# Start-up of the two feed-forward blocks: split first loads, warm-up matmuls, earlier weight loads, and derived constants computed through a rotating tile

A Trainium2 kernel in Tile, reviewed for correctness before it was run.

## The reference

~~~python
import jax
import jax.numpy as jnp
from jax import lax
import numpy as np
D_MODEL = 1024
BATCH = 1
SEQ = 1024
DEPTH = 1
HEAD_DIM = 64
BRANCH_WIDTH = 256
N_BRANCH = 4
HG_HEADS = 4
HG_CHUNK = 16
LB_FLOOR = 1e-30
RET_HEADS = 4
RET_CHUNK = 64
ATT_HEADS = 4
ATT_KV_HEADS = 2
ATT_GROUP = ATT_HEADS // ATT_KV_HEADS
WINDOW = 128
ATT_BLOCK = 128
MASK_VALUE = -1e30
LRU_WIDTH = 256
LRU_BLOCKS = 4
LRU_BLOCK_DIM = LRU_WIDTH // LRU_BLOCKS
CONV_WIDTH = 4
LRU_C = 8.0
D_FF = 2816
EPS = 1e-6
IN_SIZES = (
    BRANCH_WIDTH, BRANCH_WIDTH, BRANCH_WIDTH, BRANCH_WIDTH,
    BRANCH_WIDTH, BRANCH_WIDTH, BRANCH_WIDTH, BRANCH_WIDTH,
    ATT_HEADS * HEAD_DIM, ATT_KV_HEADS * HEAD_DIM, ATT_KV_HEADS * HEAD_DIM,
    LRU_WIDTH, LRU_WIDTH,
    N_BRANCH * D_MODEL,
)
D_IN = sum(IN_SIZES)
kernel_name = "hybrid_hgrn2_retnet_swa_rglru_macaron"
def _rmsnorm(x, w):
    xf = x.astype(jnp.float32)
    y = xf * lax.rsqrt(jnp.mean(xf * xf, axis=-1, keepdims=True) + EPS)
    return (y * w.astype(jnp.float32)).astype(x.dtype)
def _swiglu(x, wg, wu, wd):
    return (jax.nn.silu(x @ wg) * (x @ wu)) @ wd
def _split_cols(t, sizes):
    out, start = [], 0
    for s in sizes:
        out.append(t[..., start:start + s])
        start += s
    return out
def _to_chunks(t, n_heads, chunk):
    B, T, _ = t.shape
    return t.reshape(B, T // chunk, chunk, n_heads, -1).transpose(0, 3, 1, 2, 4)
def _from_chunks(o):
    B, H, N, C, d = o.shape
    return o.transpose(0, 2, 3, 1, 4).reshape(B, N * C, H * d)
def _chunk_state_scan(decay, dS):
    def step(S, inp):
        dec, ds = inp
        return dec[..., None] * S + ds, S
    S0 = jnp.zeros_like(dS[:, :, 0])
    _, S_start = lax.scan(step, S0, (jnp.moveaxis(decay, 2, 0), jnp.moveaxis(dS, 2, 0)))
    return jnp.moveaxis(S_start, 0, 2)
def _hgrn2(q, f_pre, i, g, lb, out_w):
    B, T, _ = q.shape
    H, d, C = HG_HEADS, HEAD_DIM, HG_CHUNK
    dtype = q.dtype
    z = f_pre.astype(jnp.float32)
    lb = lb.astype(jnp.float32)
    log_f = jnp.logaddexp(jnp.log(jnp.maximum(lb, LB_FLOOR)), jnp.log1p(-lb) + jax.nn.log_sigmoid(z))
    k = (1.0 - lb) * jax.nn.sigmoid(-z)
    qc = _to_chunks(q.astype(jnp.float32), H, C)
    kc = _to_chunks(k, H, C)
    vc = _to_chunks(i.astype(jnp.float32), H, C)
    b = jnp.cumsum(_to_chunks(log_f, H, C), axis=3)
    b_ref = b[:, :, :, C // 2:C // 2 + 1]
    qt = qc * jnp.exp(b - b_ref)
    kt = kc * jnp.exp(b_ref - b)
    causal = jnp.tril(jnp.ones((C, C), dtype=bool))
    att = jnp.where(causal, jnp.einsum('bhntk,bhnsk->bhnts', qt, kt), 0.0)
    o = jnp.einsum('bhnts,bhnsv->bhntv', att, vc)
    b_last = b[:, :, :, -1:]
    dS = jnp.einsum('bhnsk,bhnsv->bhnkv', kc * jnp.exp(b_last - b), vc)
    S_start = _chunk_state_scan(jnp.exp(b_last[:, :, :, 0]), dS)
    o = o + jnp.einsum('bhntk,bhnkv->bhntv', qc * jnp.exp(b), S_start)
    o = _from_chunks(o).reshape(B, T, H, d)
    o = _rmsnorm(o, out_w.reshape(H, d)) * jax.nn.sigmoid(g.astype(jnp.float32)).reshape(B, T, H, d)
    return o.reshape(B, T, H * d).astype(dtype)
def _retention(q, k, v, g, gn_w, gn_b):
    B, T, _ = q.shape
    H, d, C = RET_HEADS, HEAD_DIM, RET_CHUNK
    N = T // C
    dtype = q.dtype
    log_gamma = jnp.log1p(-jnp.exp2(-5.0 - jnp.arange(H, dtype=jnp.float32)))
    qc = _to_chunks(q.astype(jnp.float32), H, C) * d ** -0.5
    kc = _to_chunks(k.astype(jnp.float32), H, C)
    vc = _to_chunks(v.astype(jnp.float32), H, C)
    pos = jnp.arange(C, dtype=jnp.float32)
    rel = pos[:, None] - pos[None, :]
    decay = jnp.where(rel >= 0, jnp.exp(log_gamma[:, None, None] * jnp.maximum(rel, 0.0)), 0.0)
    att = jnp.einsum('bhntk,bhnsk->bhnts', qc, kc) * decay[None, :, None]
    o = jnp.einsum('bhnts,bhnsv->bhntv', att, vc)
    lg = log_gamma[None, :, None, None, None]
    dS = jnp.einsum('bhnsk,bhnsv->bhnkv', kc * jnp.exp(lg * (C - 1.0 - pos)[:, None]), vc)
    chunk_decay = jnp.broadcast_to(jnp.exp(log_gamma * C)[None, :, None, None], (B, H, N, d))
    S_start = _chunk_state_scan(chunk_decay, dS)
    o = o + jnp.einsum('bhntk,bhnkv->bhntv', qc * jnp.exp(lg * (pos + 1.0)[:, None]), S_start)
    o = _from_chunks(o).reshape(B, T, H, d)
    mu = jnp.mean(o, axis=-1, keepdims=True)
    var = jnp.mean(jnp.square(o - mu), axis=-1, keepdims=True)
    o = (o - mu) * lax.rsqrt(var + EPS) * gn_w.astype(jnp.float32).reshape(H, d) + gn_b.astype(jnp.float32).reshape(H, d)
    o = o * jax.nn.silu(g.astype(jnp.float32)).reshape(B, T, H, d)
    return o.reshape(B, T, H * d).astype(dtype)
def _swa(q, k, v, qn_w, kn_w, sinks):
    B, T, _ = q.shape
    Q, KV, G, d = ATT_BLOCK, ATT_KV_HEADS, ATT_GROUP, HEAD_DIM
    N = T // Q
    dtype = q.dtype
    q = _rmsnorm(q.reshape(B, T, KV, G, d), qn_w).astype(jnp.float32)
    k = _rmsnorm(k.reshape(B, T, KV, d), kn_w).astype(jnp.float32)
    v = v.reshape(B, T, KV, d).astype(jnp.float32)
    qb = q.reshape(B, N, Q, KV, G, d)
    def with_prev(t):
        tb = t.reshape(B, N, Q, KV, d)
        prev = jnp.concatenate([jnp.zeros_like(tb[:, :1]), tb[:, :-1]], axis=1)
        return jnp.concatenate([prev, tb], axis=2)
    kw, vw = with_prev(k), with_prev(v)
    s = jnp.einsum('bnqkgd,bnskd->bnkgqs', qb, kw) * d ** -0.5
    dist = jnp.arange(Q)[:, None] + Q - jnp.arange(2 * Q)[None, :]
    valid = (dist >= 0) & (dist < WINDOW)
    valid = valid[None] & ((jnp.arange(N)[:, None, None] > 0) | (jnp.arange(2 * Q)[None, None, :] >= Q))
    slopes = jnp.exp2(-8.0 * jnp.arange(1, ATT_HEADS + 1, dtype=jnp.float32) / ATT_HEADS).reshape(KV, G, 1, 1)
    s = s - slopes * dist.astype(jnp.float32)
    s = jnp.where(valid[None, :, None, None], s, MASK_VALUE)
    sink = jnp.broadcast_to(sinks.astype(jnp.float32).reshape(1, 1, KV, G, 1, 1), s.shape[:-1] + (1,))
    p = jax.nn.softmax(jnp.concatenate([s, sink], axis=-1), axis=-1)[..., :-1]
    o = jnp.einsum('bnkgqs,bnskd->bnqkgd', p, vw)
    return o.reshape(B, T, KV * G * d).astype(dtype)
def _rglru(xb, gb, conv_w, conv_b, wa, ba, wx, bx, lam):
    B, T, W = xb.shape
    dtype = xb.dtype
    xf = xb.astype(jnp.float32)
    xp = jnp.pad(xf, ((0, 0), (CONV_WIDTH - 1, 0), (0, 0)))
    xc = conv_b.astype(jnp.float32)
    for j in range(CONV_WIDTH):
        xc = xc + xp[:, j:j + T] * conv_w[j].astype(jnp.float32)
    xr = xc.reshape(B, T, LRU_BLOCKS, LRU_BLOCK_DIM)
    r = jax.nn.sigmoid(jnp.einsum('btnc,nce->btne', xr, wa.astype(jnp.float32)).reshape(B, T, W) + ba.astype(jnp.float32))
    i = jax.nn.sigmoid(jnp.einsum('btnc,nce->btne', xr, wx.astype(jnp.float32)).reshape(B, T, W) + bx.astype(jnp.float32))
    log_a = -LRU_C * r * jax.nn.softplus(-lam.astype(jnp.float32))
    a = jnp.exp(log_a)
    u = jnp.sqrt(-jnp.expm1(2.0 * log_a)) * (i * xc)
    def combine(left, right):
        a_l, b_l = left
        a_r, b_r = right
        return a_l * a_r, a_r * b_l + b_r
    _, h = lax.associative_scan(combine, (a, u), axis=1)
    y = h * jax.nn.gelu(gb.astype(jnp.float32))
    return y.astype(dtype)
def setup_inputs(seed: int = 0) -> dict:
    key = jax.random.key(seed)
    kit = iter(jax.random.split(key, 40))
    L, D, F, W, bd = DEPTH, D_MODEL, D_FF, BRANCH_WIDTH, LRU_BLOCK_DIM
    def normal(shape, scale):
        return scale * jax.random.normal(next(kit), shape, jnp.float32)
    def gain(shape):
        return 1.0 + normal(shape, 0.02)
    x = normal((BATCH, SEQ, D), 1.0)
    ffn1_norm = gain((L, D))
    ffn1_wg = normal((L, D, F), D ** -0.5)
    ffn1_wu = normal((L, D, F), D ** -0.5)
    ffn1_wd = normal((L, F, D), F ** -0.5)
    mix_norm = gain((L, D))
    w_in = normal((L, D, D_IN), D ** -0.5)
    gate_bias = normal((L, N_BRANCH, D), 0.02)
    hgrn_lb_logits = normal((L, W), 0.5)
    hgrn_out_norm = gain((L, W))
    ret_gn_w = gain((L, W))
    ret_gn_b = normal((L, W), 0.02)
    attn_q_norm = gain((L, HEAD_DIM))
    attn_k_norm = gain((L, HEAD_DIM))
    attn_sinks = normal((L, ATT_HEADS), 1.0)
    lru_conv_w = normal((L, CONV_WIDTH, LRU_WIDTH), CONV_WIDTH ** -0.5)
    lru_conv_b = normal((L, LRU_WIDTH), 0.02)
    lru_wa = normal((L, LRU_BLOCKS, bd, bd), bd ** -0.5)
    lru_ba = normal((L, LRU_WIDTH), 0.02)
    lru_wx = normal((L, LRU_BLOCKS, bd, bd), bd ** -0.5)
    lru_bx = normal((L, LRU_WIDTH), 0.02)
    u = jax.random.uniform(next(kit), (L, LRU_WIDTH), jnp.float32, 0.9, 0.999)
    a0 = u ** (1.0 / LRU_C)
    lru_lambda = jnp.log(a0) - jnp.log1p(-a0)
    w_branch = normal((L, N_BRANCH, W, D), W ** -0.5)
    w_out = normal((L, D, D), D ** -0.5)
    ffn2_norm = gain((L, D))
    ffn2_wg = normal((L, D, F), D ** -0.5)
    ffn2_wu = normal((L, D, F), D ** -0.5)
    ffn2_wd = normal((L, F, D), F ** -0.5)
    return {
        "x": x, "ffn1_norm": ffn1_norm, "ffn1_wg": ffn1_wg, "ffn1_wu": ffn1_wu, "ffn1_wd": ffn1_wd,
        "mix_norm": mix_norm, "w_in": w_in, "gate_bias": gate_bias,
        "hgrn_lb_logits": hgrn_lb_logits, "hgrn_out_norm": hgrn_out_norm,
        "ret_gn_w": ret_gn_w, "ret_gn_b": ret_gn_b,
        "attn_q_norm": attn_q_norm, "attn_k_norm": attn_k_norm, "attn_sinks": attn_sinks,
        "lru_conv_w": lru_conv_w, "lru_conv_b": lru_conv_b, "lru_wa": lru_wa, "lru_ba": lru_ba,
        "lru_wx": lru_wx, "lru_bx": lru_bx, "lru_lambda": lru_lambda,
        "w_branch": w_branch, "w_out": w_out,
        "ffn2_norm": ffn2_norm, "ffn2_wg": ffn2_wg, "ffn2_wu": ffn2_wu, "ffn2_wd": ffn2_wd,
    }
def reference(x, ffn1_norm, ffn1_wg, ffn1_wu, ffn1_wd, mix_norm, w_in, gate_bias,
              hgrn_lb_logits, hgrn_out_norm, ret_gn_w, ret_gn_b,
              attn_q_norm, attn_k_norm, attn_sinks,
              lru_conv_w, lru_conv_b, lru_wa, lru_ba, lru_wx, lru_bx, lru_lambda,
              w_branch, w_out, ffn2_norm, ffn2_wg, ffn2_wu, ffn2_wd):
    B, T, D = x.shape
    lb_p = jax.nn.softmax(hgrn_lb_logits.astype(jnp.float32), axis=0)
    lower_bounds = jnp.cumsum(lb_p, axis=0) - lb_p[0:1]
    for l in range(DEPTH):
        x = x + 0.5 * _swiglu(_rmsnorm(x, ffn1_norm[l]), ffn1_wg[l], ffn1_wu[l], ffn1_wd[l])
        h = _rmsnorm(x, mix_norm[l])
        proj = h @ w_in[l]
        (hq, hf, hi, hg, rq, rk, rv, rg, aq, ak, av, lx, lg, gate_pre) = _split_cols(proj, IN_SIZES)
        y_a = _hgrn2(hq, hf, hi, hg, lower_bounds[l], hgrn_out_norm[l])
        y_b = _retention(rq, rk, rv, rg, ret_gn_w[l], ret_gn_b[l])
        y_c = _swa(aq, ak, av, attn_q_norm[l], attn_k_norm[l], attn_sinks[l])
        y_d = _rglru(lx, lg, lru_conv_w[l], lru_conv_b[l], lru_wa[l], lru_ba[l],
                     lru_wx[l], lru_bx[l], lru_lambda[l])
        gates = jax.nn.sigmoid(gate_pre.astype(jnp.float32).reshape(B, T, N_BRANCH, D)
                               + gate_bias[l].astype(jnp.float32)).astype(x.dtype)
        merged = gates[:, :, 0] * (y_a @ w_branch[l, 0])
        merged = merged + gates[:, :, 1] * (y_b @ w_branch[l, 1])
        merged = merged + gates[:, :, 2] * (y_c @ w_branch[l, 2])
        merged = merged + gates[:, :, 3] * (y_d @ w_branch[l, 3])
        x = x + merged @ w_out[l]
        x = x + 0.5 * _swiglu(_rmsnorm(x, ffn2_norm[l]), ffn2_wg[l], ffn2_wu[l], ffn2_wd[l])
    return x
_first_inputs = setup_inputs
def setup_inputs(seed=0):
    import zlib
    import numpy as np
    out = dict(_first_inputs(seed))
    spreads = {}
    factors = {'ffn1_norm': 5.033,
     'mix_norm': 2.952,
     'gate_bias': 8.0,
     'hgrn_out_norm': 200.0,
     'ret_gn_w': 79.666,
     'ret_gn_b': 80.597,
     'attn_q_norm': 158.66,
     'attn_k_norm': 132.356,
     'attn_sinks': 200.0,
     'lru_ba': 190.273,
     'lru_bx': 177.969,
     'ffn2_norm': 32.869,
     'lru_conv_b': 15.038}
    for name, (base, spread) in spreads.items():
        noise = np.random.default_rng([zlib.crc32(name.encode()), seed]).standard_normal(out[name].shape)
        drawn = base * np.exp(spread * noise) if base else spread * noise
        out[name] = jnp.asarray(drawn.astype(out[name].dtype))
    for name, factor in factors.items():
        out[name] = (out[name] * factor).astype(out[name].dtype)
    return out
_narrow_inputs = setup_inputs
def setup_inputs(seed=0):
    out = dict(_narrow_inputs(seed))
    wider = {'hgrn_out_norm': 3.66,
     'attn_q_norm': 12.0,
     'attn_k_norm': 12.0,
     'attn_sinks': 12.0,
     'lru_ba': 3.19,
     'lru_wx': 3.46,
     'lru_lambda': 3.65}
    for name, times in wider.items():
        mean = out[name].mean()
        out[name] = (mean + times * (out[name] - mean)).astype(out[name].dtype)
    return out
_drawn_inputs = setup_inputs
def setup_inputs(seed=0):
    import zlib
    import numpy as np
    out = dict(_drawn_inputs(seed))
    spreads = {}
    factors = {'attn_q_norm': 22.035,
     'attn_k_norm': 19.795,
     'lru_conv_b': 3.346,
     'lru_wa': 2.67,
     'lru_bx': 5.872,
     'lru_wx': 2.955}
    for name, (base, spread) in spreads.items():
        noise = np.random.default_rng([zlib.crc32(name.encode()), seed]).standard_normal(out[name].shape)
        drawn = base * np.exp(spread * noise) if base else spread * noise
        out[name] = jnp.asarray(drawn.astype(out[name].dtype))
    for name, factor in factors.items():
        out[name] = (out[name] * factor).astype(out[name].dtype)
    return out
~~~

## The kernel before

This version passed the check below.

Parts that the change does not touch are left out, as marked.

~~~python
import math
from contextlib import ExitStack
import numpy as np
import concourse.bass as bass
import concourse.tile as tile
from concourse import mybir
from concourse._compat import with_exitstack
F32 = mybir.dt.float32
F32R = mybir.dt.float32r
I32 = mybir.dt.int32
AF = mybir.ActivationFunctionType
ALU = mybir.AluOpType
AX = mybir.AxisListType
P = 128
T = 1024
D = 1024
F = 2816
NF = F // P
NK = D // P
TH = 512
TQ = 256
EPS = 1e-6
LB_FLOOR = 1e-30
LN_SPLIT = 1e-19
LRU_C = 8.0
MASK_VALUE = -1e30
NBLK = T // P
LINE = 16
# ... lines 29 to 71 left out
class Net:
    def __init__(self, ctx, tc, a, cols):
        self.tc, self.nc, self.a = tc, tc.nc, a
        pool = lambda name, **kw: ctx.enter_context(tc.tile_pool(name=name, **kw))
        self.cpool = pool("const", bufs=1)
        self.npool = pool("norm", bufs=1)
        self.hpools = [pool("h0", bufs=8), pool("h1", bufs=8)]
        self.wide = {k: pool(k, bufs=b, reuse_waits="tile") for k, b in {"raw": 3, "rg": 4, "rt": 2}.items()}
        self.w, self.wo = Weights(self.nc, 2), Weights(self.nc, 2)
        self.w.alloc = self.wo.alloc = self.weight
# ... lines 82 to 89 left out
    def column(self, name):
        return self.cpool.tile([P, LINE], F32, tag=name, name=name)[:, :1]
    def narrow(self, w, tag, name, bufs):
        return self.npool.tile([P, LINE], F32, tag=tag, name=name, bufs=bufs)[:, :w]
    def const(self, name, pool=None):
        src = self.a[name]
        t = (pool or self.cpool).tile([P, src.shape[1]], F32, tag="c_" + name, name="c_" + name, bufs=1)
        self.nc.sync.dma_start(t, src)
        return t
    def col(self, name):
        s = self.cols[name]
        return self.small[:, s[0] : s[1]]
    def psums(self, ctx, n, name):
        pool = lambda k, b: ctx.enter_context(
            self.tc.tile_pool(name=name + k, bufs=b, space=bass.MemoryType.PSUM, reuse_waits="tile")
# ... lines 105 to 107 left out
    def ps(self, name):
        return self.psum.tile([P, TH], F32, tag="ps", name=name)
    def pm(self, name):
        return self.psum_m.tile([P, TH], F32, tag=self.pm_tag, name=name)
    def weight(self, tag, dtype, name):
        return self.wide[tag].tile([P, 2, TH], dtype, tag=tag, name=name).rearrange("p a b -> p (a b)")
    def h_tile(self, q, name, dtype=F32R):
        return self.hpools[q].tile([P, 2, TH], dtype, tag="h", name=name)
# ... lines 116 to 141 left out
    def norm_half(self, xs, q, work, gain, name, out, pause):
# ... lines 143 to 147 left out
        for kp in range(4):
# ... lines 149 to 156 left out
            yield 1
    def add_square(self, x, work, first, on_vector=False):
        nc = self.nc
        sq = work[:, 0] if first else work[:, 1]
        if on_vector:
            nc.vector.tensor_tensor(sq, x, x, op=ALU.mult)
        else:
            nc.scalar.activation(sq, x, AF.Square)
        if not first:
            nc.vector.tensor_tensor(work[:, 0], work[:, 0], sq, op=ALU.add)
    def unit(self, i, h, q, name):
        whi, wlo = self.w.get(i)
        out = self.ps(f"{name}q{q}")
        mm = self.nc.tensor.matmul
        for k in range(NK):
            s = slice(k * P, (k + 1) * P)
            hi, lo = (h[q][part][k // 2][:, k % 2] for part in range(2))
            mm(out, whi[:, s], hi, start=k == 0, stop=False)
            mm(out, whi[:, s], lo, start=False, stop=False)
# ... lines 176 to 179 left out
    def jobs(self, n, finish):
        for q in range(2):
            if finish and q == 1:
                self.bg.finish()
            for u in range(3):
                yield u, q
        for u in range(3, n):
            yield u, 0
            yield u, 1
    def load_x(self, alloc, src, q, name, first=None):
        xs = []
        for kp in range(4):
            x = alloc(f"{name}x{kp}")
            part = src[2 * kp : 2 * kp + 2, :, q * TH : (q + 1) * TH].rearrange("k p t -> p k t")
            if first and kp == 0:
                self.nc.sync.dma_start(x[:, 0], part[:, 0])
                first()
                self.nc.sync.dma_start(x[:, 1], part[:, 1])
            else:
                self.nc.sync.dma_start(x, part)
            xs.append(x)
        return xs
    def product(self, xs, q, c, w, plan, operand, steps, dst, name):
        nc = self.nc
        mm = nc.tensor.matmul
        outs = [self.ps(f"{name}{c}{t}") for t in range(4)]
        for s in range(steps):
            whi, wlo = w.get(plan[s])
            ahi, alo = operand(s)
            for t in range(4):
                for j in range(2):
                    first, last = s == 0 and j == 0, s == steps - 1 and j == 1
                    m = slice(j * TH + t * P, j * TH + (t + 1) * P)
                    mm(outs[t], whi[:, m], ahi[:, j], start=first, stop=False)
                    mm(outs[t], whi[:, m], alo[:, j], start=False, stop=False)
                    mm(outs[t], wlo[:, m], ahi[:, j], start=False, stop=last)
        for t in range(4):
            k = 4 * c + t
            x = xs[k // 2][:, k % 2]
            nc.vector.tensor_tensor(x, outs[t], x, op=ALU.add)
            nc.sync.dma_start(dst[k, :, q * TH : (q + 1) * TH], x)
    def derive(self):
        nc = self.nc
        self.ones = self.const("ones")
        self.ones_r = self.cpool.tile([P, P], F32R, tag="ones_r", name="ones_r")
        nc.scalar.activation(self.ones_r, self.ones, AF.Copy)
        d = self.cpool.tile([P, 32], F32, tag="derived", name="derived")
        at = [0]
        def new(n):
            at[0] += n
            return d[:, at[0] - n : at[0]]
        V = nc.vector
        logits = self.col("lb_logits")
        e, p, lb = new(2), new(2), new(2)
        V.tensor_tensor(e, logits, logits, op=ALU.subtract)
        nc.scalar.activation(e, e, AF.Exp)
        V.reciprocal(p, e)
        V.tensor_tensor(p, p, e, op=ALU.mult)
        V.tensor_tensor(lb, p, p, op=ALU.subtract)
        self.lb_floor, self.oml = new(2), new(2)
        V.tensor_scalar(self.lb_floor, lb, LB_FLOOR, None, op0=ALU.max)
        V.tensor_scalar(self.oml, lb, -1.0, 1.0, op0=ALU.mult, op1=ALU.add)
        self.half = {}
        for k, by in (("hg_norm", -0.5), ("gn_w", -0.5), ("q_norm", -0.0625), ("k_norm", -0.5)):
            c = self.col(k)
            self.half[k] = new(c.shape[1])
            V.tensor_scalar(self.half[k], c, by, None, op0=ALU.mult)
        lam = self.col("lru_lambda")
        neg, t, z, z2, s = new(2), new(2), new(2), new(2), new(2)
        V.tensor_scalar(neg, lam, -1.0, None, op0=ALU.mult)
        V.tensor_tensor(t, neg, lam, op=ALU.max)
        nc.scalar.activation(t, t, AF.Exp, scale=-1.0)
        V.tensor_scalar(z, t, 2.0, None, op0=ALU.add)
        V.reciprocal(z, z)
        V.tensor_tensor(z, z, t, op=ALU.mult)
        V.tensor_tensor(z2, z, z, op=ALU.mult)
        V.tensor_scalar(s, z2, 1.0 / 19, 1.0 / 17, op0=ALU.mult, op1=ALU.add)
# ... lines 257 to 264 left out
    def two_parts(self, pool, src, tags, name):
        hi, lo = (pool.tile([P, TH], F32R, tag=tag, name=name + part, bufs=1) for tag, part in zip(tags, ("hi", "lo")))
        self.nc.scalar.activation(hi, src, AF.Copy)
        self.nc.gpsimd.tensor_tensor(lo, src, hi.bitcast(F32), op=ALU.subtract)
        return hi, lo
    def head_mean(self, parts, name):
        ms = self.pm(name)[:, : parts[0].shape[1]]
        for i, part in enumerate(parts):
            ones = self.ones if part.dtype == F32 else self.ones_r
            self.nc.tensor.matmul(ms, ones, part, start=i == 0, stop=i + 1 == len(parts))
        return ms
    def rstd_wide(self, ms, y, y2):
# ... lines 277 to 282 left out
    def new_y(self, pool, name):
        return [
            [pool.tile([P, 2, TH], F32R, tag="y", name=f"{name}{part}{q}") for part in ("hi", "lo")] for q in range(2)
        ]
    def put_y(self, y, src, t0):
        nc = self.nc
        n = src.shape[2]
        q, s = t0 // TH, slice(t0 % TH, t0 % TH + n)
        hi, lo = y[q]
        nc.scalar.activation(hi[:, :, s], src, AF.Copy)
        nc.vector.tensor_tensor(lo[:, :, s], src, hi[:, :, s].bitcast(F32), op=ALU.subtract)
    def spill(self, stage, name, q, ps):
        nc = self.nc
        st = stage.tile([P, TH], F32, tag="stage", name=f"st_{name}{q}")
        (nc.scalar.copy if q == 0 else nc.vector.tensor_copy)(st, ps)
        nc.sync.dma_start(self.a["spill"][SPILL[name], :, q * TH : (q + 1) * TH], st)
    def reload(self, pool, first, n, t0, w, tag, **kw):
        i = SPILL[first]
        t = pool.tile([P, n, w], F32, tag=tag, name=f"{tag}_{t0}", **kw)
        self.nc.sync.dma_start(t, self.a["spill"][i : i + n, :, t0 : t0 + w].rearrange("f p t -> p f t"))
        return t
    def a_setup(self, pool):
        nc = self.nc
        self.A = A = {"turned": 0}
        for k in ("k", "b", "q"):
            A[k] = pool.tile([P, 2, T], F32, tag="A" + k, name="A" + k, bufs=1)
        A["v"] = pool.tile([P, NBLK, 2 * P], F32, tag="Av", name="Av", bufs=1)
# ... lines 310 to 312 left out
        A["qbx"] = pool.tile([P, 2, 16, 2, 16], F32, tag="Aqbx", name="Aqbx", bufs=1)
        nc.gpsimd.memset(A["qbx"], 0.0)
        A["att"] = [pool.tile([P, 4, P], F32, tag=f"Aatt{i}", name=f"Aatt{i}", bufs=1) for i in range(2)]
        for t in A["att"]:
            nc.gpsimd.memset(t, 0.0)
    def a_evac(self, pool, what, ft, q, ps):
        nc, A = self.nc, self.A
        s = slice(q * TH, (q + 1) * TH)
        if what == "f":
# ... lines 322 to 324 left out
            f = pool.tile([P, TH], F32, tag="stage", name="f")
            f2 = pool.tile([P, TH], F32, tag="stage", name="f2")
# ... lines 327 to 337 left out
        else:
            st = pool.tile([P, TH], F32, tag="vst", name="vst", bufs=2)
# ... lines 340 to 350 left out
    def a_decays(self, pool, quarter):
        nc, A = self.nc, self.A
        V = nc.vector
        c16 = lambda t: t.rearrange("p f (c t) -> p f c t", t=16)
        qq, kk, bb = (c16(A[x][:, :, quarter * TQ : (quarter + 1) * TQ]) for x in "qkb")
        new = lambda n: pool.tile([P, 2, 16, 16], F32, tag="A" + n, name="A" + n, bufs=1)
# ... lines 357 to 364 left out
        dec = pool.tile([P, 2, 16], F32, tag="Adec", name="Adec", bufs=2)
# ... lines 366 to 370 left out
    def a_expand(self, pool, n):
        out = []
        for i in range(4):
            vx = pool.tile([P, 8, 64], F32, tag="Avx", name="Avx", bufs=4)
# ... lines 375 to 416 left out
    def mixer_a(self, pool, y):
        nc, A = self.nc, self.A
        V, mm = nc.vector, nc.tensor.matmul
        state = pool.tile([P, 2, 8, 64], F32, tag="AS", name="S0", bufs=2)
# ... lines 421 to 426 left out
        for quarter in range(4):
# ... lines 428 to 435 left out
            kd = pool.tile([P, 2, 2 * P], F32, tag="Akd", name="Akd", bufs=1)
# ... lines 437 to 452 left out
            o = pool.tile([P, 2, TQ], F32, tag="Ao", name="Ao", bufs=1)
            sq = pool.tile([P, 2, TQ], F32, tag="Asq", name="Asq", bufs=1)
            for b in range(2):
                n = 2 * quarter + b
                following = pool.tile([P, 2, 8, 64], F32, tag="AS", name=f"S{n + 1}", bufs=2) if n + 1 < NBLK else None
# ... lines 458 to 468 left out
            r = pool.tile([P, 2, TQ], F32, tag="Ar", name="Ar", bufs=1)
            r2 = pool.tile([P, 2, TQ], F32, tag="Asq", name="Ar2", bufs=1)
# ... lines 471 to 481 left out
    def mixer_b(self, pool, y):
# ... lines 483 to 488 left out
        state = pool.tile([P, 2, 64], F32, tag="BS", name="BS", bufs=3)
        nc.gpsimd.memset(state, 0.0)
        yield 4
        for quarter in range(4):
            t0 = quarter * TQ
            rq, rk, rv, rg = loaded
            kt = pool.tile([P, 2, 2 * P], F32, tag="Bkt", name="Bkt", bufs=1)
            vt = pool.tile([P, 2, 2 * P], F32, tag="Bvt", name="Bvt", bufs=1)
# ... lines 497 to 521 left out
            for h in range(2):
                att = pool.tile([P, 2, 2, P], F32, tag=f"Batt{h}", name="Batt", bufs=1)
# ... lines 524 to 534 left out
            for b in range(2):
                following = pool.tile([P, 2, 64], F32, tag="BS", name="BS", bufs=3)
# ... lines 537 to 548 left out
            o = pool.tile([P, 2, TQ], F32, tag="Bo", name="Bo", bufs=1)
# ... lines 550 to 566 left out
            sq = pool.tile([P, 2, TQ], F32, tag="Bsq", name="Bsq", bufs=1)
# ... lines 568 to 571 left out
            r = pool.tile([P, 2, TQ], F32, tag="Br", name="Br", bufs=1)
            r2 = pool.tile([P, 2, TQ], F32, tag="Bsq", name="Br2", bufs=1)
# ... lines 574 to 586 left out
    def c_load(self, pool, t0, before):
# ... lines 588 to 590 left out
        kn = pool.tile([P, 3 * P], F32, tag="Ckn", name="Ckn", bufs=2)
        vt = pool.tile([P, 3, P], F32, tag="Cvt", name="Cvt", bufs=2)
# ... lines 593 to 596 left out
    def c_scores(self, pool, n, bias, qn, kn):
# ... lines 598 to 603 left out
        s = pool.tile([P, 4, 2 * P], F32, tag="Cs", name="Cs", bufs=2)[:, :, :nk]
# ... lines 605 to 613 left out
        neg, tot, es = (pool.tile([P, 4], F32, tag="C" + x, name="C" + x, bufs=2) for x in ("neg", "tot", "es"))
# ... lines 615 to 626 left out
    def c_turn(self, pool, s):
# ... lines 628 to 630 left out
        for i in range(2):
# ... lines 632 to 636 left out
            pt = pool.tile([P, TH], F32, tag="Cpt", name="Cpt", bufs=2)
# ... lines 638 to 654 left out
    def c_squares(self, pool, aq, akv, vt):
        nc = self.nc
        work = []
        for src, what in ((akv[:, 0], "k"), (aq.rearrange("p g t -> p (g t)"), "q")):
            sq = pool.tile(list(src.shape), F32, tag="Csq" + what, name="Csq", bufs=1)
# ... lines 660 to 666 left out
    def c_norms(self, pool, work, kn):
        V = self.nc.vector
        for src, what, sq, parts in work:
            ms = self.head_mean(parts, "cms")
            r = pool.tile(list(src.shape), F32, tag="Cr" + what, name="Cr", bufs=1)
            self.rstd_wide(ms, r, sq)
            out = kn[:, P:] if what == "k" else pool.tile(list(src.shape), F32, tag="Cqn", name="Cqn", bufs=1)
# ... lines 674 to 707 left out
    def d_weights(self, pool):
        nc = self.nc
        bd = pool.tile([P, 2, 2, P], F32, tag="Dbd", name="Dbd", bufs=1)
# ... lines 711 to 719 left out
    def mixer_d(self, pool, y):
# ... lines 721 to 723 left out
        carry = pool.tile([P, 2], F32, tag="Dcarry", name="Dcarry", bufs=1)
# ... lines 725 to 727 left out
        for q in range(2):
            for ft in range(2):
                new = lambda n, b=1: pool.tile([P, TH], F32, tag="D" + n, name="D" + n, bufs=b)
                f1 = slice(ft, ft + 1)
                x = pool.tile([P, TH + 3], F32, tag="Dx", name="Dx", bufs=2)
# ... lines 733 to 778 left out
    def mix(self, h, plan_in, plan_gates):
        nc, tc = self.nc, self.tc
        parts = {}
        with ExitStack() as es:
            self.psums(es, 4, "m")
            pool = lambda name, **kw: es.enter_context(tc.tile_pool(name=name, **kw))
            y0pool = pool("y0", bufs=4)
            with tc.tile_pool(name="mixA", bufs=1) as pa, tc.tile_pool(name="stage", bufs=3) as stage:
# ... lines 787 to 803 left out
            merged = [
                [mpool.tile([P, 2, TH], F32, tag="m", name=f"m{c}{q}") for q in range(2)] for c in range(NK // 2)
# ... lines 806 to 808 left out
            for i, branch in enumerate(order):
                es2 = ExitStack()
                with es2:
                    if i + 1 < len(order):
                        wp = es2.enter_context(tc.tile_pool(name="mix" + order[i + 1], bufs=1))
# ... lines 814 to 828 left out
    def gate_unit(self, pool, plan, h, branch, ct, y, merged, first):
# ... lines 830 to 832 left out
        raw = pool.tile([P, 2 * P], F32, tag="wbraw", name=f"wb{branch}{ct}")
        nc.sync.dma_start(raw, self.a["w_branch"][b, ct])
        hi = pool.tile([P, 2, P], F32R, tag="wbhi", name="wbhi")
        lo = pool.tile([P, 2, P], F32R, tag="wblo", name="wblo")
# ... lines 837 to 839 left out
        for q in range(2):
# ... lines 841 to 847 left out
            g = pool.tile([P, TH], F32, tag="gt", name="gt")
# ... lines 849 to 855 left out
PROJ = (
    "hq0 hq1 hg0 hg1 hf0 hf1 hi0 hi1 lx0 lx1 lg0 lg1 ak av aq0 aq1 rq0 rq1 rk0 rk1 rv0 rv1 rg0 rg1".split()
)
SPILL = {n: i for i, n in enumerate(PROJ[2:4] + PROJ[8:])}
X0 = ("a", "a", "a", "u")
class Ffn:
    NAMES = ("A11", "S2", "A12", "S1", "S4", "S3", "A22")
    def __init__(self, net, n, es):
        self.net, self.nc, self.n = net, net.nc, n
        pool = lambda name, bufs: es.enter_context(
            net.tc.tile_pool(name=f"{name}{n}", bufs=bufs, reuse_waits="tile")
# ... lines 867 to 875 left out
    def t4(self, tag, name, dtype=F32):
# ... lines 877 to 879 left out
        return self.wide[tag].tile([P, 2, TH], dtype, tag=tag, name=name)
    def t2(self, tag, name, dtype=F32):
        return self.narrow[tag].tile([P, TH], dtype, tag=tag, name=f"{name}_{self.n}")
    def split(self, src, hi, lo):
        self.nc.scalar.activation(hi, src, AF.Copy)
        self.nc.vector.tensor_tensor(lo, src, hi.bitcast(F32), op=ALU.subtract)
# ... lines 886 to 908 left out
    def left_split(self, name, xs):
        self.xc[name] = tiles = self.xc_tiles(name)
        for kp in range(2):
            self.split(xs[kp], *tiles[kp])
    def left_cross(self, a11, a21):
        for kp in range(2):
            self.nc.vector.tensor_tensor(a11[kp], a11[kp], a21[kp], op=ALU.subtract)
            self.scaled(a11[kp], 2 * kp)
    def left_s2(self, a11, a22):
        self.s2 = [self.t4("xc", f"S2{kp}") for kp in range(2)]
        for kp in range(2):
            self.scaled_with(self.s2[kp], a22[kp], 4 + 2 * kp, a11[kp], ALU.subtract)
# ... lines 921 to 931 left out
    def square(self, x, q, kp):
        sq = self.t4("xc", f"sq{q}{kp}")
        self.nc.scalar.activation(sq, x, AF.Square)
        self.squares.setdefault(q, []).append(sq)
# ... lines 936 to 940 left out
    def mean(self, q):
        if self.ms is None:
            self.ms = self.net.pm(f"ms{self.n}")
        sq = self.squares[q][0]
        for t in range(4):
            for j in range(2):
                at = 4 * q + t
                part = sq[:, j, t * P : (t + 1) * P]
                self.nc.tensor.matmul(
                    self.ms[:, at : at + 1], part, self.net.mean_col, start=j == 0, stop=j == 1
                )
    def rms(self):
        nc, net = self.nc, self.net
        for q in range(2):
            self.mean(q)
        v = net.narrow(8, "rs_v", f"v{self.n}", 2)
        nc.vector.tensor_scalar(v, self.ms[:, :8], EPS, None, op0=ALU.add)
        self.rs = net.rsqrt(v, f"f{self.n}")
    def spread(self):
        nc, net = self.nc, self.net
        self.scale = self.t4("scale", "scale")
        for q in range(2):
            r = net.pm(f"r{self.n}{q}")
            for t in range(4):
                col = self.rs[:, 4 * q + t : 4 * q + t + 1].broadcast_to([P, P])
                nc.tensor.matmul(r[:, t * P : (t + 1) * P], col, net.ident, start=True, stop=True)
            nc.scalar.copy(self.scale[:, q], r)
    def load(self, i):
        t = self.t4("raw", f"gu{i}")
        self.nc.sync.dma_start(t.rearrange("p a b -> p (a b)"), self.net.a[f"wgu{self.n}"][i])
        return t
    def prep_gate(self, f):
        if f in self.preps or f >= NF:
            return
        g = self.load(2 * f)
        gs = self.split(g, *(self.t4("rg", f"g{part}{f}", F32R) for part in ("hi", "lo")))
        self.raw_gate[f] = g
        self.preps[f] = {name: tuple(x[:, j] for x in gs) for j, name in enumerate(("A11", "A12"))}
    def prep_up(self, f):
        if f >= NF or "S2" in self.preps[f]:
            return
        V = self.nc.vector
        g = self.raw_gate.pop(f) if f in self.raw_gate else self.load(2 * f)
        u = self.load(2 * f + 1)
        V.tensor_tensor(u[:, 0], u[:, 1], u[:, 0], op=ALU.subtract)
        tt = self.t4("tt", f"tt{f}")
        V.tensor_tensor(tt[:, 0], u[:, 0], g[:, 0], op=ALU.add)
        V.tensor_tensor(tt[:, 1], u[:, 1], tt[:, 0], op=ALU.subtract)
        ts = self.split(tt, *(self.t4("rt", f"t{part}{f}", F32R) for part in ("hi", "lo")))
        us = self.split(u, *(self.t4("ru", f"u{part}{f}", F32R) for part in ("hi", "lo")))
        V.tensor_tensor(g[:, 1], g[:, 1], tt[:, 0], op=ALU.subtract)
        vs = self.split(g[:, 1], *(self.t2("v", f"v{part}{f}", F32R) for part in ("hi", "lo")))
        half = lambda pair, j: tuple(x[:, j] for x in pair)
        self.preps[f] |= {"S2": half(ts, 0), "S1": half(ts, 1), "S3": half(us, 0), "S4": half(us, 1), "A22": vs}
    def one(self, ps, f, name, start=True):
        mm = self.nc.tensor.matmul
        whi, wlo = self.preps[f][name]
        for k in range(4):
            s = slice(k * P, (k + 1) * P)
            hi, lo = (t[:, k % 2] for t in self.xc[name][k // 2])
            mm(ps, whi[:, s], hi, start=start and k == 0, stop=False, skip_group_check=True)
            mm(ps, whi[:, s], lo, start=False, stop=False, skip_group_check=True)
            mm(ps, wlo[:, s], hi, start=False, stop=k == 3, skip_group_check=True)
            if k % 2:
                self.net.bg.tick()
    def first(self, f):
        ps = self.net.ps(f"X{f}")
        self.one(ps, f, "A11")
        t = self.t2("t", f"t{f}")
        self.nc.scalar.copy(t, ps)
        return ps, t
    def second(self, f, ps):
        self.one(ps, f, "A12", start=False)
        g = self.t4("a", f"a{f}")
        self.nc.scalar.copy(g[:, 0], ps)
        return g
    def rest(self, f, t, g, x=None):
        nc, net = self.nc, self.net
        V = nc.vector
        def ps_of(name):
            ps = net.ps(f"{name}p{f}")
            self.one(ps, f, name)
            return ps
        V.tensor_tensor(t, ps_of("S2"), t, op=ALU.add)
        if g is None:
            g = self.second(f, x)
        w = self.t2("t", f"w{f}")
        V.tensor_tensor(w, ps_of("S1"), t, op=ALU.add)
        u = self.t4("u", f"u{f}")
        V.tensor_tensor(u[:, 0], ps_of("S4"), w, op=ALU.add)
        V.tensor_tensor(g[:, 1], ps_of("A22"), t, op=ALU.add)
        ps = ps_of("S3")
        V.tensor_tensor(g[:, 1], ps, g[:, 1], op=ALU.add)
        V.tensor_tensor(u[:, 1], ps, w, op=ALU.add)
        return lambda: self.act(f, g, u)
    def act(self, f, g, u):
        nc = self.nc
        V = nc.vector
# ... lines 1039 to 1047 left out
    def spill(self, c, even, odd):
        nc = self.nc
        V = nc.vector
        a11, a21, a12, a22 = even[:, 0], even[:, 1], odd[:, 0], odd[:, 1]
        s1, s2, s3, s4 = (self.t2("s", f"s{i}_{c}") for i in range(1, 5))
        V.tensor_tensor(s1, a21, a22, op=ALU.add)
        V.tensor_tensor(s2, s1, a11, op=ALU.subtract)
        V.tensor_tensor(s4, a12, s2, op=ALU.subtract)
        V.tensor_tensor(s3, a11, a21, op=ALU.subtract)
        for name, t in zip(self.NAMES, (a11, s2, a12, s1, s4, s3, a22)):
            nc.sync.dma_start(self.net.a["acts"][self.NAMES.index(name), c], t)
    def plain_right(self, f, j):
        tag = "rg" if f == 0 else ("rt", "ru")[j]
        raw = self.load(2 * f + j)
        self.plain[f, j] = self.split(raw, *(self.t4(tag, f"p{part}{f}{j}", F32R) for part in ("hi", "lo")))
    def half(self, f, q):
        mm = self.nc.tensor.matmul
        names = (("A11", "A12"), ("A21", "A22"))[q]
        for j in range(2):
            whi, wlo = self.plain[f, j]
            ps = self.net.ps(f"h{f}{q}{j}")
            for k in range(NK):
                s = slice(k % 4 * P, (k % 4 + 1) * P)
                hi, lo = (t[:, k % 2] for t in self.xc[names[k // 4]][k % 4 // 2])
                mm(ps, whi[:, k // 4, s], hi, start=k == 0, stop=False, skip_group_check=True)
                mm(ps, whi[:, k // 4, s], lo, start=False, stop=False, skip_group_check=True)
                mm(ps, wlo[:, k // 4, s], hi, start=False, stop=k == NK - 1, skip_group_check=True)
            self.early[f, q, j] = t = self.t2("ts"[q], f"e{f}{q}{j}")
            self.nc.scalar.copy(t, ps)
    def early_act(self, f):
        nc = self.nc
        V = nc.vector
        a = self.t4("a", f"a{f}")
        for q in range(2):
            g, u = (self.early[f, q, j] for j in range(2))
# ... lines 1083 to 1087 left out
    def gate_up(self, also):
        for f in range(2):
            self.early_act(f)
        for f in range(2, NF):
            self.prep_up(f)
            self.prep_gate(f + 1)
            x, t = self.first(f)
            self.rest(f, t, None, x)()
            if f == 3:
                also()
    def down(self, residual, dst, after):
        nc, net = self.nc, self.net
        V, mm = nc.vector, nc.tensor.matmul
        n = NF // 2
        steps = (n + 1) // 2
        place = {(0, 0): ["h0"] * 6, (0, 1): ["h1"] * 2 + ["xc"] * 4, (1, 0): ["h1"] * 6, (1, 1): ["h0"] * 2 + ["xc"] * 4}
        raw = {}
        later = [(i, 1, s) for s in range(steps) for i in range(2)] + [(1, 0, s) for s in range(steps)]
        def load(kh, nh, s):
            w = min(2, n - 2 * s)
            t = self.t4(place[kh, nh][s], f"wd{kh}{nh}{s}")
            src = net.a[f"wd{self.n}"][2 * s : 2 * s + w, kh, nh].rearrange("c p t -> p c t")
            nc.sync.dma_start(t[:, :w], src)
            raw[kh, nh, s] = t[:, :w]
        def sums(name, s):
            b = {(i, j): raw[i, j, s] for i in range(2) for j in range(2) if (i, j, s) in raw}
            if name == "S2":
                V.tensor_tensor(b[0, 1], b[1, 1], b[0, 1], op=ALU.subtract)
# ... lines 1116 to 1118 left out
        def right(name, s):
            at = {"A11": (0, 0), "S2": (0, 0), "A12": (1, 0), "S4": (1, 1), "S3": (0, 1), "A22": (1, 0)}
            if name != "S1":
                return raw[at[name] + (s,)]
            t = self.t4("tt", f"T1{s}")[:, : raw[0, 0, s].shape[1]]
            V.tensor_tensor(t, raw[1, 1, s], raw[0, 0, s], op=ALU.subtract)
            return t
        def factors(name, s):
            w = min(2, n - 2 * s)
            i = order.index((name, s))
            if name == "A11":
                load(0, 0, s)
            a = self.t4("raw", f"in{name}{s}")[:, :w]
            nc.sync.dma_start(a, net.a["acts"][self.NAMES.index(name), 2 * s : 2 * s + w].rearrange("c p t -> p c t"))
            for _ in range(2):
                if i and later:
                    load(*later.pop(0))
            b = right(name, s)
            what = [f"{x}{name}{s}" for x in ("ahi", "dhi", "alo", "dlo")]
            if w == 1:
                hi, bhi, lo, blo = (
                    self.t2(tag, x, F32R).rearrange("p (a b) -> p a b", a=1) for tag, x in zip(("v", "v", "v", "t"), what)
                )
            else:
                full = i - i // steps
                tags = ("rt", "rt", "ru", "ru") if full % 2 else ("rg",) * 4
                hi, bhi, lo, blo = (self.t4(tag, x, F32R) for tag, x in zip(tags, what))
            return self.split(a, hi, lo), self.split(b, bhi, blo)
        order = [(name, s) for name in self.NAMES for s in range(steps)]
        ready, summed = {}, set()
        def get(i):
            for j in range(i, min(i + 5, len(order))):
                if j not in summed and order[j][0] in ("S2", "S1"):
                    sums(*order[j])
                    summed.add(j)
# ... lines 1154 to 1156 left out
            return ready.pop(order[i])
        def accumulate(name, outs, start=True):
            i0 = self.NAMES.index(name) * steps
            for s in range(steps):
# ... lines 1161 to 1191 left out
        alpha = accumulate("A11", new("A"))
        ts = [self.t2("t", f"dt{i}") for i in range(4)]
        for i in range(4):
            nc.scalar.activation(ts[i], alpha[i], AF.Copy, scale=0.5)
# ... lines 1196 to 1203 left out
        beta = accumulate("S1", new("C"))
        ws = [self.t2("s", f"dw{i}") for i in range(4)]
        for i in range(4):
            add_half(ws[i], beta[i], ts[i])
# ... lines 1208 to 1223 left out
        for i in range(4):
# ... lines 1225 to 1228 left out
            add_half(x, beta[i], x)
        net.bg.finish()
        alpha = accumulate("A22", new("F"))
        for i in range(4):
# ... lines 1233 to 1238 left out
def build(ctx, tc, a, cols):
    n = Net(ctx, tc, a, cols)
    nc = n.nc
    plan_in = [n.w.plan(a["w_in"][u], "gpsimd") for u in range(len(PROJ))]
    plan_gates = {
        b: [n.w.plan(a["w_in"][len(PROJ) + "abcd".index(b) * NK + ct], "gpsimd") for ct in range(NK)] for b in "adcb"
    }
    plan_out = [[[n.wo.plan(a["w_out"][c, s]) for s in range(4)] for c in range(2)] for _ in range(2)]
    halves = [None, None]
    ctx.enter_context(tc.manual_schedule(engines={mybir.EngineType.PE}))
    def to_mix(q, xs, work):
        halves[q] = ([], [])
        pause = ((8, 4), (4, 2))[q]
        n.bg.add(n.norm_half(xs, q, work, n.col("mix_norm"), f"nm{q}", halves[q], pause))
    def left(ffn, x0, x1, engine, late):
        for j in range(2):
            ffn.plain_right(1, j)
        ffn.half(0, 0)
        for q, kp in late[:4]:
            ffn.square((x0, x1)[q][kp], q, kp)
            ffn.add_squares(engine)
        ffn.left_plain("A21", x1[:2], 0)
        ffn.left_plain("A22", x1[2:], 4)
        ffn.half(1, 0)
        for q, kp in late[4:]:
            ffn.square((x0, x1)[q][kp], q, kp)
            ffn.add_squares(engine)
        ffn.half(0, 1)
        ffn.rms()
        ffn.left_cross(x0[:2], x1[:2])
        ffn.left_s2(x0[:2], x1[2:])
        ffn.half(1, 1)
        ffn.prep_gate(2)
        ffn.prep_up(2)
        ffn.spread()
        ffn.left_s1(x1[:2], x1[2:])
        ffn.left_rest(x0[:2], x0[2:])
    with ExitStack() as es:
        n.psums(es, 8, "f1")
        ffn = Ffn(n, 1, es)
        tags = iter(X0 + ("xc",) * 4)
        def load(q, k):
            x = ffn.t4(next(tags), f"n{q}x{k}")
            part = a["x"][2 * k : 2 * k + 2, :, q * TH : (q + 1) * TH].rearrange("k p t -> p k t")
            nc.sync.dma_start(x, part)
            return x
        x0 = [load(0, 0)]
        ffn.plain_right(0, 0)
        x0.append(load(0, 1))
        ffn.left_plain("A11", x0, 0)
        x0 += [load(0, k) for k in (2, 3)]
        ffn.left_plain("A12", x0[2:], 4)
        ffn.plain_right(0, 1)
        n.ident = n.const("ident")
        x1 = [load(1, k) for k in range(4)]
        left(ffn, x0, x1, nc.vector, [(q, kp) for q in range(2) for kp in range(4)])
        ffn.gate_up(n.derive)
        ffn.down(a["x"], a["x1"], to_mix)
    parts = n.mix(list(halves), plan_in, plan_gates)
    with ExitStack() as es:
        n.psums(es, 8, "f2")
        ffn = Ffn(n, 2, es)
        tags = iter(X0 + ("xc",) * 4)
        x = {}
        for q in range(2):
            x[q] = n.load_x(lambda name: ffn.t4(next(tags), name), a["x1"], q, f"o{q}")
            for c in range(2):
                n.product(
                    x[q], q, c, n.wo, plan_out[q][c], lambda s: parts[q, s], 4, a["x2"], f"o{q}"
                )
                for kp in (2 * c, 2 * c + 1):
                    ffn.square(x[q][kp], q, kp)
                ffn.add_squares(nc.gpsimd)
                if q == 0:
                    ffn.left_plain(("A11", "A12")[c], x[q][2 * c : 2 * c + 2], 4 * c)
        for j in range(2):
            ffn.plain_right(0, j)
        left(ffn, x[0], x[1], nc.gpsimd, [])
        ffn.gate_up(lambda: None)
        ffn.down(a["x2"], a["out"], None)
def constants():
    o = {"ident": np.eye(P)}
    p = np.arange(P)
    o["ones"] = (p[:, None] // 64 == p[None, :] // 64) / 64.0
    o["seg16"] = np.tile(np.arange(TH) % 16 != 0, (P, 1))
    t = np.arange(16)
    own = p[:, None] // 16 == np.arange(8)[None, :]
    o["mask16"] = (own[:, :, None] & (t[None, None, :] >= (p % 16)[:, None, None])).reshape(P, -1)
# ... lines 1327 to 1340 left out
def lay_out(i):
# ... lines 1342 to 1344 left out
    for n, names in ((1, "ffn1"), (2, "ffn2")):
        gu = np.stack([i[f"{names}_wg"][0], i[f"{names}_wu"][0]])
        gu = gu.reshape(2, NK, P, NF, P).transpose(3, 0, 2, 1, 4)
        o[f"wgu{n}"] = c(gu).reshape(2 * NF, P, NK * P)
        o[f"wd{n}"] = c(i[f"{names}_wd"][0].reshape(NF // 2, 2, P, 2, TH).transpose(0, 1, 3, 2, 4))
    pair = np.arange(256).reshape(2, 2, 64).transpose(1, 0, 2).reshape(-1)
# ... lines 1351 to 1353 left out
    for name in PROJ:
        idx = np.arange(256)
        if name[:2] in ("hg", "rg", "aq"):
            idx = pair
        j = int(name[2]) if len(name) > 2 else 0
        order.append(at[name[:2]] + idx[j * P : (j + 1) * P])
    order.append(np.arange(3072, 3072 + 4 * D))
    w_in = i["w_in"][0][:, np.concatenate(order)]
    o["w_in"] = c(w_in.reshape(NK, P, -1, P).transpose(2, 1, 0, 3)).reshape(-1, P, NK * P)
    wb = i["w_branch"][0].copy()
    wb[:3] = wb[:3][:, pair]
    o["w_branch"] = c(wb.reshape(4, 2, P, NK, P).transpose(0, 3, 2, 1, 4)).reshape(4, NK, P, 2 * P)
    o["w_out"] = c(i["w_out"][0].reshape(4, 2, P, 2, TH).transpose(3, 0, 2, 1, 4)).reshape(2, 4, P, 2 * TH)
    o["lru_wa"], o["lru_wx"] = c(i["lru_wa"][0]), c(i["lru_wx"][0])
    tiles = lambda v: v.reshape(-1, P).T
    s = {k: tiles(i[k][0]) for k in ("ffn1_norm", "mix_norm", "ffn2_norm", "gate_bias")}
    s["lb_logits"] = tiles(i["hgrn_lb_logits"][0])
    s["hg_norm"] = tiles(i["hgrn_out_norm"][0][pair])
    s["gn_w"], s["gn_b"] = tiles(i["ret_gn_w"][0][pair]), tiles(i["ret_gn_b"][0][pair])
    s["q_norm"], s["k_norm"] = (np.tile(i[k][0], 2)[:, None] for k in ("attn_q_norm", "attn_k_norm"))
    s["sinks"] = np.broadcast_to(i["attn_sinks"][0], (P, 4))
    s["conv_w"] = tiles(i["lru_conv_w"][0])
    s["conv_b"] = tiles(i["lru_conv_b"][0])
    for k in ("lru_ba", "lru_bx", "lru_lambda"):
        s[k] = tiles(i[k][0])
    s["ret_decay"] = decay
# ... lines 1380 to 1386 left out
def kernel(**inputs):
# ... lines 1388 to 1391 left out
    a = {k: nc.dram_tensor(k, v.shape, mybir.dt.from_np(v.dtype), kind="ExternalInput").ap() for k, v in arrays.items()}
    a["out"] = nc.dram_tensor("out", (NK, P, T), F32, kind="ExternalOutput").ap()
    for s in ("x1", "x2"):
        a[s] = nc.dram_tensor(s, (NK, P, T), F32, kind="Internal").ap()
    a["acts"] = nc.dram_tensor("acts", (7, NF // 2, P, TH), F32, kind="Internal").ap()
    a["spill"] = nc.dram_tensor("spill", (len(SPILL), P, T), F32, kind="Internal").ap()
# ... lines 1398 to 1402 left out
~~~

## The change

The change shortens the start of the first feed-forward block. The first activation tile and the first weight tile arrive in halves, interleaved, so that their splits into high and low parts begin sooner, and the second weight pair is requested ahead of the other half of the activations. Three matmuls on zeros keep the TensorEngine active while the first data is in flight. The small derived constants are computed from a copy held in a rotating scratch tile, so that this work starts around the fourth feed-forward tile and not among the start-up work.

~~~diff
--- before.py
+++ after.py
@@ -217,10 +217,12 @@
             k = 4 * c + t
             x = xs[k // 2][:, k % 2]
             nc.vector.tensor_tensor(x, outs[t], x, op=ALU.add)
             nc.sync.dma_start(dst[k, :, q * TH : (q + 1) * TH], x)
-    def derive(self):
-        nc = self.nc
+    def derive(self, tile):
+        nc = self.nc
+        nc.scalar.copy(tile[:, : self.small.shape[1]], self.small)
+        col = lambda name: tile[:, self.cols[name][0] : self.cols[name][1]]
         self.ones = self.const("ones")
         self.ones_r = self.cpool.tile([P, P], F32R, tag="ones_r", name="ones_r")
         nc.scalar.activation(self.ones_r, self.ones, AF.Copy)
         d = self.cpool.tile([P, 32], F32, tag="derived", name="derived")
@@ -228,9 +230,9 @@
         def new(n):
             at[0] += n
             return d[:, at[0] - n : at[0]]
         V = nc.vector
-        logits = self.col("lb_logits")
+        logits = col("lb_logits")
         e, p, lb = new(2), new(2), new(2)
         V.tensor_tensor(e, logits, logits, op=ALU.subtract)
         nc.scalar.activation(e, e, AF.Exp)
         V.reciprocal(p, e)
@@ -240,12 +242,12 @@
         V.tensor_scalar(self.lb_floor, lb, LB_FLOOR, None, op0=ALU.max)
         V.tensor_scalar(self.oml, lb, -1.0, 1.0, op0=ALU.mult, op1=ALU.add)
         self.half = {}
         for k, by in (("hg_norm", -0.5), ("gn_w", -0.5), ("q_norm", -0.0625), ("k_norm", -0.5)):
-            c = self.col(k)
+            c = col(k)
             self.half[k] = new(c.shape[1])
             V.tensor_scalar(self.half[k], c, by, None, op0=ALU.mult)
-        lam = self.col("lru_lambda")
+        lam = col("lru_lambda")
         neg, t, z, z2, s = new(2), new(2), new(2), new(2), new(2)
         V.tensor_scalar(neg, lam, -1.0, None, op0=ALU.mult)
         V.tensor_tensor(t, neg, lam, op=ALU.max)
         nc.scalar.activation(t, t, AF.Exp, scale=-1.0)
@@ -964,12 +966,22 @@
             for t in range(4):
                 col = self.rs[:, 4 * q + t : 4 * q + t + 1].broadcast_to([P, P])
                 nc.tensor.matmul(r[:, t * P : (t + 1) * P], col, net.ident, start=True, stop=True)
             nc.scalar.copy(self.scale[:, q], r)
-    def load(self, i):
+    def load(self, i, pieces=1, then=None):
         t = self.t4("raw", f"gu{i}")
-        self.nc.sync.dma_start(t.rearrange("p a b -> p (a b)"), self.net.a[f"wgu{self.n}"][i])
+        n = 2 * TH // pieces
+        for j in range(pieces):
+            s = slice(j * n, (j + 1) * n)
+            self.nc.sync.dma_start(t.rearrange("p a b -> p (a b)")[:, s], self.net.a[f"wgu{self.n}"][i, :, s])
+            if then and j == 0:
+                then()
         return t
+    def warm(self):
+        z = self.t4("tt", "zeros")[:, 0]
+        self.nc.gpsimd.memset(z, 0.0)
+        for _ in range(3):
+            self.nc.tensor.matmul(self.net.ps("zeros"), z[:, :P], z, start=True, stop=True)
     def prep_gate(self, f):
         if f in self.preps or f >= NF:
             return
         g = self.load(2 * f)
@@ -1055,12 +1067,15 @@
         V.tensor_tensor(s4, a12, s2, op=ALU.subtract)
         V.tensor_tensor(s3, a11, a21, op=ALU.subtract)
         for name, t in zip(self.NAMES, (a11, s2, a12, s1, s4, s3, a22)):
             nc.sync.dma_start(self.net.a["acts"][self.NAMES.index(name), c], t)
-    def plain_right(self, f, j):
+    def plain_right(self, f, j, pieces=1, then=None):
         tag = "rg" if f == 0 else ("rt", "ru")[j]
-        raw = self.load(2 * f + j)
-        self.plain[f, j] = self.split(raw, *(self.t4(tag, f"p{part}{f}{j}", F32R) for part in ("hi", "lo")))
+        raw = self.load(2 * f + j, pieces, then)
+        self.plain[f, j] = parts = [self.t4(tag, f"p{part}{f}{j}", F32R) for part in ("hi", "lo")]
+        for i in range(pieces):
+            s = slice(2 * i // pieces, 2 * (i + 1) // pieces)
+            self.split(raw[:, s], *(t[:, s] for t in parts))
     def half(self, f, q):
         mm = self.nc.tensor.matmul
         names = (("A11", "A12"), ("A21", "A22"))[q]
         for j in range(2):
@@ -1093,9 +1108,9 @@
             self.prep_gate(f + 1)
             x, t = self.first(f)
             self.rest(f, t, None, x)()
             if f == 3:
-                also()
+                also(self.t2("t", "cols"))
     def down(self, residual, dst, after):
         nc, net = self.nc, self.net
         V, mm = nc.vector, nc.tensor.matmul
         n = NF // 2
@@ -1250,10 +1265,8 @@
         halves[q] = ([], [])
         pause = ((8, 4), (4, 2))[q]
         n.bg.add(n.norm_half(xs, q, work, n.col("mix_norm"), f"nm{q}", halves[q], pause))
     def left(ffn, x0, x1, engine, late):
-        for j in range(2):
-            ffn.plain_right(1, j)
         ffn.half(0, 0)
         for q, kp in late[:4]:
             ffn.square((x0, x1)[q][kp], q, kp)
             ffn.add_squares(engine)
@@ -1276,20 +1289,26 @@
     with ExitStack() as es:
         n.psums(es, 8, "f1")
         ffn = Ffn(n, 1, es)
         tags = iter(X0 + ("xc",) * 4)
-        def load(q, k):
+        def load(q, k, first=None):
             x = ffn.t4(next(tags), f"n{q}x{k}")
             part = a["x"][2 * k : 2 * k + 2, :, q * TH : (q + 1) * TH].rearrange("k p t -> p k t")
-            nc.sync.dma_start(x, part)
+            if first:
+                nc.sync.dma_start(x[:, 0], part[:, 0])
+                first(lambda: nc.sync.dma_start(x[:, 1], part[:, 1]))
+            else:
+                nc.sync.dma_start(x, part)
             return x
-        x0 = [load(0, 0)]
-        ffn.plain_right(0, 0)
+        ffn.warm()
+        x0 = [load(0, 0, lambda then: ffn.plain_right(0, 0, 2, then))]
         x0.append(load(0, 1))
         ffn.left_plain("A11", x0, 0)
         x0 += [load(0, k) for k in (2, 3)]
         ffn.left_plain("A12", x0[2:], 4)
         ffn.plain_right(0, 1)
+        for j in range(2):
+            ffn.plain_right(1, j)
         n.ident = n.const("ident")
         x1 = [load(1, k) for k in range(4)]
         left(ffn, x0, x1, nc.vector, [(q, kp) for q in range(2) for kp in range(4)])
         ffn.gate_up(n.derive)
@@ -1310,12 +1329,13 @@
                     ffn.square(x[q][kp], q, kp)
                 ffn.add_squares(nc.gpsimd)
                 if q == 0:
                     ffn.left_plain(("A11", "A12")[c], x[q][2 * c : 2 * c + 2], 4 * c)
-        for j in range(2):
-            ffn.plain_right(0, j)
+        for f in range(2):
+            for j in range(2):
+                ffn.plain_right(f, j)
         left(ffn, x[0], x[1], nc.gpsimd, [])
-        ffn.gate_up(lambda: None)
+        ffn.gate_up(lambda tile: None)
         ffn.down(a["x2"], a["out"], None)
 def constants():
     o = {"ident": np.eye(P)}
     p = np.arange(P)
~~~

## The check

The check is the build for the chip, then a run in the instruction-level simulator with its race detector on. The run must end, and the outputs must be finite and agree with the reference within bounds. The ways it can end:

A. it passes
B. a data race: two accesses to the same memory (SBUF, PSUM or DRAM) that nothing orders, a PSUM bank conflict among them
C. a semaphore race: a wait that different increments can meet, or an increment or clear that is not ordered with a wait and can change what the wait sees
D. deadlock or hang: instructions wait on each other for ever, whether the build finds the cycle, the simulator stops, or the run times out
E. NaN or inf turns up in an output or on the way
F. wrong values: finite, but they differ from the reference by more than the check allows
G. a read of memory that was never written or still holds another tile's data, or an access out of bounds
H. the build refuses the kernel: no space, an operand or instruction that the hardware rules do not allow, or a check of the builder such as low-precision accumulation
I. the chip stops the program with an error

## The review, before the run

**Split weight load.** With `pieces=2`, `n = 2 * TH // pieces` is 512, and the two DMAs write columns 0:512 and 512:1024 of `raw`. `slice(2 * i // pieces, 2 * (i + 1) // pieces)` gives 0:1 and 1:2 of the middle dimension, which are the same halves. With `pieces=1` it gives 0:2, the old whole-tile split. Each split therefore reads only bytes its own DMA wrote, and Tile orders the pair. `half` still unpacks `whi, wlo = self.plain[f, j]`; the value is now a list in the same order. `put_y` already calls `.bitcast(F32)` on a sliced F32R operand.

**Split activation load.** `x[:, 0]` is loaded before `first(...)`. The callback loads `x[:, 1]` once, under `if then and j == 0`. Both halves are written in code before `left_plain("A11", x0, 0)` reads them. `load_x` already used this access form.

**Slots after moving `plain_right(1, j)`.** `raw` has 3 slots. The first-write order is still gu0, gu1, gu2, gu3, so gu3 waits only for the split of gu0, which needs nothing later. `rg` takes four tiles in 4 slots and `rt` takes two in 2. `prep_gate(2)` and `prep_up(2)` still come after the last `half` that reads them. The `xc` order is unchanged. In the second block the order 00, 01, 10, 11 matches the old one, since `left` used to begin with the f=1 pair. No cycle appears.

**Warm-up.** `z` is `[:, 0]` of a `tt` tile. `nc.gpsimd.memset(z, 0.0)` fills all 512 columns, and the matmuls read only `z[:, :P]` and `z`, so nothing unwritten is read. Each output is [128, 512] fp32, exactly one PSUM bank. Three of the 8 `ps` slots are taken and never read. Their release depends only on the matmuls, and every later writer is a PE matmul with `start=True`. The Trainium skill's PSUM page says such a first matmul clears the bank's written bits, so the zeros cannot leak into a sum. PE order is manual and these matmuls come first, waiting only on the memset. The next `tt` writer is `prep_up(2)`, and Tile makes it wait for the release.

**`derive(tile)`.** The parameter shadows the module name, but the visible body uses only `self.cpool.tile`. `nc.scalar.copy(tile[:, : self.small.shape[1]], self.small)` needs the table to fit in 512 columns. The visible entries are 24 norm, 32 gate-bias and a few dozen other columns, plus `ret_decay`, whose width is not shown but looks small. The three `col` users read columns the copy wrote, and results go to `d`, so no reference to the rotating tile survives in the shown lines. Hidden lines can still use `self.col`. The copy is fp32 to fp32, so values do not change.

**Slots of tag `t`.** The early halves hold four `t` tiles at once, so there are at least 4 slots. The order at f=3 becomes t3, w3, cols, t4. `cols` is freed by vector work in `derive` that needs no later matmul. The PE's f=4 work can wait for it but cannot block it.

**Least trusted place.** `also(self.t2("t", "cols"))` also runs in the second block, where `lambda tile: None` never writes the tile. A slot is given at the first write, so this tile takes none, and t4 of that block is ordered only behind tiles that are written. The remaining doubt is whether the builder objects to a tile without any access; nothing shown says that it does.

**Numerics.** The real matmul operands and their order are unchanged.

Chances: A 87%, B 2%, C 1%, D 3%, E 0.5%, F 1%, G 2%, H 3%, I 0.5%.

Forecast: A

## The result

The version passed the check. It also gave the right result on a Trainium2 chip.

## Which parts matter

Each of these was run through the same check:

- the change without its part at lines 1254 to 1286 (from `for j in range(2):`) of the kernel before: passed the check

## Why

The change moves the first loads and adds scratch tiles, but every reader shown still follows its writer in code order, and the tile framework turns that order into waits. The full version passed the check and was right on the chip, so no lettered fault showed.

**Split loads.** In `load`, `n = 2 * TH // pieces` is 512 for `pieces=2`, so the two transfers write columns 0:512 and 512:1024. In `plain_right`, `slice(2 * i // pieces, 2 * (i + 1) // pieces)` selects the same halves as rows 0 and 1 of the middle dimension, and with `pieces=1` it selects 0:2. A bound that left one half out would leave part of the `rg` tiles unwritten when `half` reads them (not run).

**Interleaved activation.** `x[:, 0]` is loaded first, and the callback under `if then and j == 0` loads `x[:, 1]` once. Both stand before `ffn.left_plain("A11", x0, 0)` in code. Had the callback been dropped on the way from `plain_right` to `load`, half of `x` would be read unwritten (not run).

**Earlier f=1 weights.** Tag `raw` has 3 slots in `Net`, and the loads are gu0, gu1, gu2, gu3 in code order. The waiter gu3 comes after the holder gu0, and gu0 is freed by its own split, which needs no later matmul. The four `rg` tiles of f=0 fill 4 slots and the f=1, j=0 pair fills both `rt` slots. `prep_gate(2)` and `prep_up(2)` come in code after `ffn.half(0, 1)` and `ffn.half(1, 1)`, which read those tiles last.

**Warm-up.** `nc.gpsimd.memset(z, 0.0)` writes all 512 columns before the matmuls read them. Without it nothing would write the tile that they read (not run). Each output fills one bank and has no reader, so its slot depends only on its matmul. The later accumulations shown begin with `start=True` or its per-step form, so the zeros enter no sum.

**Derived constants.** The copy into `cols` precedes the `col` reads shown, and their results go to `d`, not to the rotating tile. The pass shows that the parameter table fits in the 512 columns. The `cols` tile follows w3 and precedes t4 in code. Its readers are the `col` users inside `derive`, so a later `t` tile may wait for them, but those shown need no f=4 matmul.

**The never-written tile.** The second block calls `also(self.t2("t", "cols"))` with `lambda tile: None`. The builder accepts a tile that nothing writes or reads: both runs contain this call and both passed.

**The run with a part left out.** Lines 1254 to 1286 cover the loop in `left`, the interleaved first load and the call `ffn.warm()`. Without that part the check also passes, so the rest of the change does not depend on it. The added f=1 loads, after line 1291 and in the second block at line 1314, lie outside the range by their numbers. If they stayed, f=1 was loaded twice in each block, which leaves the values unchanged because the first copies have no reader beyond their own split.

Neither run isolates the single pieces, and neither gives a time. Whether the start is faster is not settled. The hidden lines, among them the rest of `derive` and the PSUM pool sizes, are covered only by the pass itself.

## On a chip

The chip result was right, so correctness is not left open for the full version as run; the version with a part left out has only the check. Speed is: the Trainium skill's page "TensorE: Matmul & The Clock Gate" says the array speeds up after a busy window of about 3.4 µs that runs freely, and nothing shown measures whether three matmuls on zeros plus the earlier loads gain time.

## The review in hindsight

The forecast was right. The deciding step was to follow the rotating tags in first-write order, above all "gu3 waits only for the split of gu0, which needs nothing later", and to see that `cols` is freed by work that needs no later matmul. The place it trusted least, the `cols` tile that the second block never writes, was accepted by the builder, as it expected.

One real flaw is small. It wrote "Three of the 8 `ps` slots", but `psums(es, 8, "f1")` only passes the number 8, and the lines that divide banks between `ps` and `pm` are left out. The conclusion did not need the count: each warm-up tile is freed by its own matmul, so fewer slots would only serialise the three.

## What to carry to other kernels

When loads are moved earlier or cut into pieces, list the first writes of every rotating tag in the new code order, and check for each waiter that at least one holder's last reader needs nothing behind the waiter. Check that the piece bounds of the transfer and of its consumer name the same elements, and that a callback which issues a load runs before the first reader. For warm-up matmuls, check that the operands are fully written and that every later accumulation in those banks starts fresh; the Trainium skill's PSUM page says a group whose first matmul lacks the `first_mm` flag may add onto old data.
